# A change to a kernel

A Trainium2 kernel in Tile for eight cores. Each change is traced through the code before it is run; then its result is given, and at the end why.

## The inputs

From the reference program:

~~~python
D_MODEL = 1024
BATCH = 1
SEQ = 256
DEPTH = 2
N_A_LAYERS = max(1, DEPTH // 2)
N_B_LAYERS = DEPTH - N_A_LAYERS
D_RNN = D_MODEL
N_RG_BLOCKS = 8
RG_BW = D_RNN // N_RG_BLOCKS
CONV_WIDTH = 4
RG_C = 8.0
N_HEADS = 8
HEAD_DIM = 128
D_ATTN = N_HEADS * HEAD_DIM
MOBA_BLOCK = 256
MOBA_TOPK = 3
Q_CHUNK = 64
ROPE_THETA = 10000.0
EPS = 1e-6
NEG_INF = -1e30
kernel_name = "hawk_moba_yoco_hybrid"
_drawn_inputs = setup_float32
def setup_float32(seed: int = 0) -> dict:
    key = jax.random.key(0)
    ks = jax.random.split(key, 24)
    f32 = jnp.float32
    nA, nB = N_A_LAYERS, N_B_LAYERS
    def nrm(k, shape, scale):
        return jax.random.normal(k, shape, f32) * scale
    x = jax.random.normal(ks[0], (BATCH, SEQ, D_MODEL), f32)
    a_norm = 1.0 + nrm(ks[1], (nA, D_MODEL), 0.02)
    a_in_w = nrm(ks[2], (nA, D_MODEL, 2 * D_RNN), D_MODEL ** -0.5)
    a_conv_w = nrm(ks[3], (nA, CONV_WIDTH, D_RNN), CONV_WIDTH ** -0.5)
    a_conv_b = nrm(ks[4], (nA, D_RNN), 0.02)
    a_r_w = nrm(ks[5], (nA, N_RG_BLOCKS, RG_BW, RG_BW), RG_BW ** -0.5)
    a_r_b = nrm(ks[6], (nA, D_RNN), 0.02)
    a_i_w = nrm(ks[7], (nA, N_RG_BLOCKS, RG_BW, RG_BW), RG_BW ** -0.5)
    a_i_b = nrm(ks[8], (nA, D_RNN), 0.02)
    a_c = jax.random.uniform(ks[9], (nA, D_RNN), f32, 0.9, 0.999)
    a_base = a_c ** (1.0 / RG_C)
    a_lambda = jnp.log(a_base) - jnp.log1p(-a_base)
    a_out_w = nrm(ks[10], (nA, D_RNN, D_MODEL), D_RNN ** -0.5)
    kv_norm = 1.0 + nrm(ks[11], (D_MODEL,), 0.02)
    kv_w = nrm(ks[12], (D_MODEL, 2 * D_ATTN), D_MODEL ** -0.5)
    k_norm = 1.0 + nrm(ks[13], (HEAD_DIM,), 0.02)
    b_norm = 1.0 + nrm(ks[14], (nB, D_MODEL), 0.02)
    b_in_w = nrm(ks[15], (nB, D_MODEL, 2 * D_ATTN), D_MODEL ** -0.5)
    q_norm = 1.0 + nrm(ks[16], (nB, HEAD_DIM), 0.02)
    b_out_w = nrm(ks[17], (nB, D_ATTN, D_MODEL), D_ATTN ** -0.5)
    return {"x": x, "a_norm": a_norm, "a_in_w": a_in_w, "a_conv_w": a_conv_w, "a_conv_b": a_conv_b,
            "a_r_w": a_r_w, "a_r_b": a_r_b, "a_i_w": a_i_w, "a_i_b": a_i_b, "a_lambda": a_lambda,
            "a_out_w": a_out_w, "kv_norm": kv_norm, "kv_w": kv_w, "k_norm": k_norm,
            "b_norm": b_norm, "b_in_w": b_in_w, "q_norm": q_norm, "b_out_w": b_out_w}
def setup_float32(seed=0):
    import zlib
    import numpy as np
    out = dict(_drawn_inputs(seed))
    spreads = {}
    factors = {'a_norm': 6.02,
     'a_r_b': 8.0,
     'a_i_b': 8.0,
     'kv_norm': 8.0,
     'k_norm': 8.0,
     'b_norm': 8.0,
     'q_norm': 8.0}
    for name, (base, spread) in spreads.items():
        noise = np.random.default_rng([zlib.crc32(name.encode()), seed]).standard_normal(out[name].shape)
        drawn = base * np.exp(spread * noise) if base else spread * noise
        out[name] = __import__('jax').numpy.asarray(drawn.astype(out[name].dtype))
    for name, factor in factors.items():
        out[name] = (out[name] * factor).astype(out[name].dtype)
    return out
def setup_inputs():
    return {k: jnp.asarray(v).astype(jnp.bfloat16) for k, v in setup_float32(0).items()}
~~~

## The kernel

This version passes the check below. Lines that stand in the diff are not repeated here, as marked.

~~~python
import math
import numpy as np
import concourse.bass as bass
from concourse import mybir
BF = mybir.dt.bfloat16
HF = mybir.dt.float16
F32 = mybir.dt.float32
AF = mybir.ActivationFunctionType
ALU = mybir.AluOpType
P = 128
EPS = 1e-6
NEG = -1e30
RG_C = 8.0
SYNC = mybir.DependencyInfo(mybir.DependencyClass.Sync, mybir.DependencyReason.DATA)
def input_shard_spec():
    c = ("core_a", "core_b", "hbm")
    return {
        "a_conv_w": (None, None, c),
        "a_conv_b": (None, c),
        "a_r_w": (None, c, None, None),
        "a_r_b": (None, c),
        "a_i_w": (None, c, None, None),
        "a_i_b": (None, c),
        "a_lambda": (None, c),
        "a_out_w": (None, None, c),
        "b_out_w": (None, None, c),
    }
def rope_table():
    half = 64
    inv = 10000.0 ** (-np.arange(half, dtype=np.float32) / np.float32(half))
    ang = inv[:, None].astype(np.float32) * np.arange(256, dtype=np.float32)[None, :]
    ang = np.concatenate([ang, ang], axis=0)
    return np.stack([np.cos(ang), np.sin(ang)], axis=1).astype(np.float32)
def kernel(tc, ins, outs):
# ... lines 35 to 126 stand in the diff
    x2g = [st([P, 8, P], HF, f"x2g{t}") for t in range(2)]
    og = [st([P, P], HF, f"og{t}") for t in range(2)]
    ogg = [st([P, 8, P], HF, f"ogg{t}") for t in range(2)]
# ... lines 130 to 135 stand in the diff
        def gather(i, dst, src):
            inc = cc.remote_dma_broadcast_einops(
# ... lines 138 to 219 stand in the diff
        ti = st([P, 256], F32, "ti")
        tg = st([P, 2, P], F32, "tg")
# ... lines 222 to 230 stand in the diff
        V.tensor_tensor(w[:], a[:], a[:], ALU.mult)
        V.scalar_tensor_tensor(w[:], w[:], 1.0, tl[:], ALU.add, ALU.mult)
        for t in range(2):
            tt = slice(t * P, (t + 1) * P)
            S.activation(w[:, tt], w[:, tt], AF.Sqrt, scale=1.0 / 16)
        S.preload_act_table_set("natural_log_exp_and_others")
# ... lines 237 to 249 stand in the diff
            V.tensor_tensor_scan(
                hs[:, tt], a[:, tt], bt[:, tt],
                0.0 if t == 0 else hs[:, t * P - 1 : t * P], ALU.mult, ALU.add,
# ... lines 253 to 376 stand in the diff
                out[0, t * P : (t + 1) * P, :], obg[t][:].rearrange("p k n -> p (k n)")
            )
~~~

## The check

Each version is built for the chip and then run in the instruction-level simulator with its race detector on. The run must end, and the outputs must be finite and agree with the reference within bounds. A version can fail by a data race, a semaphore race, a deadlock, NaN or inf, wrong values, a read of memory that it has not written, or a refusal by the build. The simulator fills memory that was never written with NaN and refuses most reads of bytes that still belong to an earlier tile. Tile gives a tile its slot at its first write; tiles of one tag take their slots in the order in which the code first writes them, while other ready work may be reordered; a deadlock over slots is found when the kernel is built.

## Change 1, to the kernel above

~~~diff
--- before.py
+++ after.py
@@ -35,92 +35,17 @@
     nc = tc.nc
     tab_d = nc.inline_tensor(rope_table(), name="rope_tab")
     with tc.tile_pool(name="sb", bufs=1) as sb, tc.tile_pool(
-        name="ps", bufs=7, space=bass.MemoryType.PSUM
-    ) as pp, tc.tile_pool(name="psw", bufs=1, space=bass.MemoryType.PSUM) as pw:
+        name="ps", bufs=1, space=bass.MemoryType.PSUM
+    ) as pp:
         with tc.manual_schedule():
-            body(tc, nc, ins, outs[0], tab_d, sb, pp, pw)
-def body(tc, nc, ins, out, tab_d, sb, pp, pw):
-    def ps(shape, dt=F32):
-        return pp.tile(shape, dt, name="ps", tag="ps")
+            body(tc, nc, ins, outs[0], tab_d, sb, pp)
+def body(tc, nc, ins, out, tab_d, sb, pp):
+    def ps(bank, shape, dt=F32):
+        return pp.tile(shape, dt, name="ps_" + bank, tag=bank)
     def st(shape, dt, name):
         return sb.tile(shape, dt, name=name)
     V, S, G, PE, SY = nc.vector, nc.scalar, nc.gpsimd, nc.tensor, nc.sync
     x = ins["x"]
-    xt = [st([P, 1024], BF, f"x{t}") for t in range(2)]
-    wA = st([P, 2, 8, P], BF, "wA")
-    prmA = st([8, P], BF, "prmA")
-    prmB = st([8, P], BF, "prmB")
-    prmC = st([18, P], BF, "prmC")
-    rw = st([P, 2, P], BF, "rw")
-    SY.dma_start(xt[0][:], x[0, 0:P, :])
-    S.dma_start(prmA[:], ins["a_norm"][0].rearrange("(k p) -> k p", p=P))
-    SY.dma_start(xt[1][:], x[0, P : 2 * P, :])
-    SY.dma_start(prmB[0:4], ins["a_conv_w"][0])
-    acol = S.partition_id() * P
-    wa_src = ins["a_in_w"][0].rearrange("(k p) n -> p k n", p=P)
-    S.dma_start(wA[:, 0], wa_src[:, :, bass.ds(acol, P)])
-    SY.dma_start(rw[:, 0], ins["a_r_w"][0, 0])
-    SY.dma_start(rw[:, 1], ins["a_i_w"][0, 0])
-    for row, nm in ((4, "a_lambda"), (5, "a_r_b"), (6, "a_i_b"), (7, "a_conv_b")):
-        SY.dma_start(prmB[row : row + 1], ins[nm][:, :])
-    S.dma_start(wA[:, 1], wa_src[:, :, bass.ds(acol + 1024, P)])
-    S.preload_act_table_set("softplus")
-    col = SY.partition_id() * P
-    xc = st([P, 2, P], BF, "xc")
-    SY.dma_start(prmC[0:8], ins["kv_norm"].rearrange("(k p) -> k p", p=P))
-    SY.dma_start(prmC[8:16], ins["b_norm"][0].rearrange("(k p) -> k p", p=P))
-    SY.dma_start(prmC[16:17], ins["k_norm"][:].unsqueeze(0))
-    SY.dma_start(prmC[17:18], ins["q_norm"][:, :])
-    SY.dma_start(xc[:], x[0].rearrange("(t p) d -> p t d", p=P)[:, :, bass.ds(col, P)])
-    wAo = st([P, 8, P], BF, "wAo")
-    SY.dma_start(wAo[:], ins["a_out_w"][0].rearrange("(k p) n -> p k n", p=P))
-    W4r = st([P, 4, 8, P], BF, "W4r")
-    W4 = st([P, 4, 8, P], HF, "W4")
-    kv_src = ins["kv_w"].rearrange("(k p) n -> p k n", p=P)
-    b_src = ins["b_in_w"][0].rearrange("(k p) n -> p k n", p=P)
-    tab = st([P, 2, 256], F32, "tab")
-    SY.dma_start(W4r[:, 0], kv_src[:, :, bass.ds(col, P)])
-    SY.dma_start(tab[:], tab_d[:, :, :])
-    SY.dma_start(W4r[:, 1], b_src[:, :, bass.ds(col, P)])
-    ident = st([P, P], BF, "ident")
-    mask = st([P, P], BF, "mask")
-    rot = st([P, P], BF, "rot")
-    idh = st([P, P], HF, "idh")
-    ones = st([P, P], BF, "ones")
-    onef = st([P, 1], F32, "onef")
-    epsb = st([P, 1], F32, "epsb")
-    mhalf = st([P, 2], F32, "mhalf")
-    xbn = st([P, 4 + 256], HF, "xbn")
-    wrm = st([P, 512], BF, "wrm")
-    V.memset(ones[:], 1.0)
-    V.memset(wrm[:], 0.0)
-    V.memset(onef[:], 1.0)
-    V.memset(epsb[:], EPS)
-    V.memset(mhalf[:], -0.5)
-    V.memset(xbn[:, 0:4], 0.0)
-    G.memset(ident[:], 0.0)
-    G.affine_select(
-        ident[:], ident[:], pattern=[[-1, P]], base=0, channel_multiplier=1,
-        compare_op=ALU.not_equal, fill=1.0,
-    )
-    G.memset(mask[:], 0.0)
-    G.affine_select(
-        mask[:], mask[:], pattern=[[-1, P]], base=0, channel_multiplier=1,
-        compare_op=ALU.is_ge, fill=NEG,
-    )
-    G.memset(rot[:], 0.0)
-    G.affine_select(
-        rot[:], rot[:], pattern=[[-1, P]], base=-64, channel_multiplier=1,
-        compare_op=ALU.not_equal, fill=-1.0,
-    )
-    G.affine_select(
-        rot[:], rot[:], pattern=[[-1, P]], base=64, channel_multiplier=1,
-        compare_op=ALU.not_equal, fill=1.0,
-    )
-    wps = pw.tile([P, 512], F32, name="wps")
-    def warm(n, w=512):
-        for _ in range(n):
-            PE.matmul(wps[:, 0:w], ones[:], wrm[:, 0:w], start=True, stop=True)
     y = [st([P, P], HF, f"y{t}") for t in range(2)]
     yg = [st([P, 8, P], HF, f"yg{t}") for t in range(2)]
     x2b = [st([P, P], HF, f"x2b{t}") for t in range(2)]
@@ -130,6 +55,31 @@
     ob = [st([P, P], BF, f"ob{t}") for t in range(2)]
     obg = [st([P, 8, P], BF, f"obg{t}") for t in range(2)]
     bufs = yg + x2g + ogg + obg
+    xt = [st([P, 1024], BF, f"x{t}") for t in range(2)]
+    wA = st([P, 2, 8, P], BF, "wA")
+    prmA = st([8, P], BF, "prmA")
+    prmB = st([8, P], BF, "prmB")
+    prmC = st([18, P], BF, "prmC")
+    rw = st([P, 2, P], BF, "rw")
+    xc = st([P, 2, P], BF, "xc")
+    wAo = st([P, 8, P], BF, "wAo")
+    wBo = st([P, 8, P], BF, "wBo")
+    W4r = st([P, 4, 8, P], BF, "W4r")
+    W4 = st([P, 4, 8, P], HF, "W4")
+    tab = st([P, 2, 256], F32, "tab")
+    wa_src = ins["a_in_w"][0].rearrange("(k p) n -> p k n", p=P)
+    kv_src = ins["kv_w"].rearrange("(k p) n -> p k n", p=P)
+    b_src = ins["b_in_w"][0].rearrange("(k p) n -> p k n", p=P)
+    ident = st([P, P], BF, "ident")
+    mask = st([P, P], BF, "mask")
+    rot = st([P, P], BF, "rot")
+    idh = st([P, P], HF, "idh")
+    ones = st([P, P], BF, "ones")
+    onef = st([P, 1], F32, "onef")
+    mhalf = st([P, 2], F32, "mhalf")
+    epsb = st([P, 1], F32, "epsb")
+    xbn = st([P, 4 + 256], HF, "xbn")
+    wrm = st([P, 512], BF, "wrm")
     with tc.collective(
         replica_groups=[list(range(8))], shared_outs=[b[:] for b in bufs], sems=8
     ) as cc:
@@ -138,82 +88,141 @@
                 dst[:], src[:], remote_sem=cc.sems[i], repeat="R p f -> S p R f"
             )
             cc.wait_inc(cc.sems[i], inc, acquire=[dst[:]])
-            return cc.last_trigger
+        SY.dma_start(xt[0][:], x[0, 0:P, :])
+        S.preload_act_table_set("softplus")
+        S.dma_start(prmA[:], ins["a_norm"][0].rearrange("(k p) -> k p", p=P))
+        SY.dma_start(xt[1][:], x[0, P : 2 * P, :])
+        SY.dma_start(prmB[0:4], ins["a_conv_w"][0])
+        acol = S.partition_id() * P
+        S.dma_start(wA[:, 0], wa_src[:, :, bass.ds(acol, P)])
+        SY.dma_start(rw[:, 0], ins["a_r_w"][0, 0])
+        SY.dma_start(rw[:, 1], ins["a_i_w"][0, 0])
+        S.dma_start(wA[:, 1], wa_src[:, :, bass.ds(acol + 1024, P)])
+        col = SY.partition_id() * P
+        SY.dma_start(wAo[:], ins["a_out_w"][0].rearrange("(k p) n -> p k n", p=P))
+        SY.dma_start(W4r[:, 0], kv_src[:, :, bass.ds(col, P)])
+        SY.dma_start(W4r[:, 1], b_src[:, :, bass.ds(col, P)])
+        SY.dma_start(xc[:], x[0].rearrange("(t p) d -> p t d", p=P)[:, :, bass.ds(col, P)])
+        SY.dma_start(tab[:], tab_d[:, :, :])
+        SY.dma_start(W4r[:, 2, 0:4], b_src[:, 0:4, bass.ds(col + 1024, P)])
+        V.memset(ones[:], 1.0)
+        V.memset(wrm[:], 0.0)
+        V.memset(onef[:], 1.0)
+        V.memset(mhalf[:], -0.5)
+        V.memset(epsb[:], EPS)
+        V.memset(xbn[:, 0:4], 0.0)
+        G.memset(ident[:], 0.0)
+        G.affine_select(
+            ident[:], ident[:], pattern=[[-1, P]], base=0, channel_multiplier=1,
+            compare_op=ALU.not_equal, fill=1.0,
+        )
+        for row, nm in ((4, "a_lambda"), (5, "a_r_b"), (6, "a_i_b"), (7, "a_conv_b")):
+            G.dma_start(prmB[row : row + 1], ins[nm][:, :])
+        wps = ps("h", [P, 512])
+        def warm(n, w=512):
+            for _ in range(n):
+                PE.matmul(wps[:, 0:w], ones[:], wrm[:, 0:w], start=True, stop=True)
         warm(5)
         V.tensor_copy(idh[:], ident[:])
-        anp = ps([P, 8], BF)
-        PE.transpose(anp[:], prmA[:], ident[0:8, 0:8])
         an = st([P, 8], BF, "an")
-        V.tensor_copy(an[:], anp[:])
+        anf = st([P, 8], F32, "anf")
         xT = [st([P, 8, P], HF, f"xT{t}") for t in range(2)]
         ss = st([P, 2], F32, "ss")
         rs = st([P, 2], F32, "rs")
         dg = st([P, 2, P], HF, "dg")
-        rbc = st([P, 2, P], F32, "rbc")
-        rbc_ps = ps([P, 2, P])
         junk = st([P, 1024], BF, "junk")
-        for t in range(2):
-            xp = ps([P, 8, P], BF)
-            for k in range(8):
-                PE.transpose(xp[:, k], xt[t][:, k * P : (k + 1) * P], ident[:])
-            for h in range(2):
-                ks = slice(4 * h, 4 * h + 4)
-                V.tensor_tensor(
-                    xT[t][:, ks], xp[:, ks], an[:, ks].unsqueeze(2).to_broadcast([P, 4, P]), ALU.mult
-                )
-            S.activation(junk[:], xt[t][:], AF.Square, accum_out=ss[:, t : t + 1])
-        for t in range(2):
+        xp = [[ps("bcde"[2 * t + h], [P, 4, P], BF) for h in range(2)] for t in range(2)]
+        for k in range(8):
+            PE.transpose(xp[0][k // 4][:, k % 4], xt[0][:, k * P : (k + 1) * P], ident[:])
+            if k == 1:
+                anp = ps("a", [P, 8], BF)
+                PE.transpose(anp[:], prmA[:], ident[0:8, 0:8])
+        for k in range(8):
+            PE.transpose(xp[1][k // 4][:, k % 4], xt[1][:, k * P : (k + 1) * P], ident[:])
+        warm(2, 256)
+        def evac(t, h):
+            ks = slice(4 * h, 4 * h + 4)
+            V.tensor_tensor(
+                xT[t][:, ks], xp[t][h][:], an[:, ks].unsqueeze(2).to_broadcast([P, 4, P]), ALU.mult
+            )
+        def rstd(t):
             tt = slice(t, t + 1)
             V.tensor_scalar(ss[:, tt], ss[:, tt], 1.0 / 1024, EPS, ALU.mult, ALU.add)
             G.tensor_tensor(rs[:, tt], ss[:, tt], mhalf[:, tt], ALU.pow)
-        prB = ps([P, 8], BF)
-        PE.transpose(prB[:], prmB[:], ident[0:8, 0:8])
+        V.tensor_copy(an[:], anp[:])
+        V.tensor_copy(anf[:], anp[:])
+        evac(0, 0)
+        evac(0, 1)
+        for t in range(2):
+            S.activation(junk[:], xt[t][:], AF.Square, accum_out=ss[:, t : t + 1])
+        rstd(0)
+        evac(1, 0)
+        rstd(1)
+        V.tensor_scalar(dg[:, 0], ident[:], rs[:, 0:1], None, ALU.mult)
+        V.tensor_tensor(
+            xT[1][:, 4:6], xp[1][1][:, 0:2], an[:, 4:6].unsqueeze(2).to_broadcast([P, 2, P]), ALU.mult
+        )
+        for k in (6, 7):
+            S.activation(xT[1][:, k], xp[1][1][:, k - 4], AF.Copy, scale=anf[:, k : k + 1])
+        prB = ps("a", [P, 8], BF)
         prb = st([P, 8], F32, "prb")
         prh = st([P, 8], BF, "prh")
-        xb_ps = ps([P, 2, P])
-        for t in range(2):
-            for k in range(8):
-                PE.matmul(xb_ps[:, t], wA[:, 0, k], xT[t][:, k], start=k == 0, stop=k == 7)
-        for t in range(2):
-            V.tensor_scalar(dg[:, t], ident[:], rs[:, t : t + 1], None, ALU.mult)
-            PE.matmul(rbc_ps[:, t], ones[:], dg[:, t], start=True, stop=True)
+        rbc_ps = ps("f", [P, 2, P])
+        xb_ps = ps("g", [P, 2, P])
+        for k in range(8):
+            PE.matmul(xb_ps[:, 0], wA[:, 0, k], xT[0][:, k], start=k == 0, stop=k == 7)
+        PE.transpose(prB[:], prmB[:], ident[0:8, 0:8])
+        PE.matmul(rbc_ps[:, 0], ones[:], dg[:, 0], start=True, stop=True)
+        for k in range(8):
+            PE.matmul(xb_ps[:, 1], wA[:, 0, k], xT[1][:, k], start=k == 0, stop=k == 7)
+        V.tensor_copy(prh[:], prB[:])
+        V.tensor_scalar(dg[:, 1], ident[:], rs[:, 1:2], None, ALU.mult)
+        PE.matmul(rbc_ps[:, 1], ones[:], dg[:, 1], start=True, stop=True)
         V.tensor_copy(prb[:], prB[:])
-        V.tensor_copy(prh[:], prB[:])
+        rwk = st([P, 3, 4, P], HF, "rwk")
+        for k in range(4):
+            V.tensor_scalar(rwk[:, 0, k], rw[:, 0], prb[:, k : k + 1], None, ALU.mult)
+        rbc = st([P, 2, P], F32, "rbc")
+        sp = st([P, 1], F32, "sp")
         S.copy(rbc[:], rbc_ps[:])
-        sp = st([P, 1], F32, "sp")
         S.activation(sp[:], prb[:, 4:5], AF.Softplus, scale=-1.0)
         S.preload_act_table_set("exp_and_others")
-        rwk = st([P, 3, 4, P], HF, "rwk")
-        cwb = prh[:, 0:4].unsqueeze(2).to_broadcast([P, 4, P])
-        V.tensor_tensor(rwk[:, 0], rw[:, 0].unsqueeze(1).to_broadcast([P, 4, P]), cwb, ALU.mult)
         V.tensor_tensor(
             xbn[:, 4:260].rearrange("p (t f) -> p t f", t=2), xb_ps[:], rbc[:], ALU.mult
         )
-        ri_ps = ps([P, 2, 256])
-        cv_ps = ps([P, 256])
-        gb_ps = ps([P, 2])
-        for k in range(4):
-            PE.matmul(ri_ps[:, 0], rwk[:, 0, k], xbn[:, 1 + k : 257 + k], start=k == 0, stop=k == 3)
+        for k in range(4):
+            G.tensor_scalar(rwk[:, 2, k], ident[:], prb[:, k : k + 1], None, ALU.mult)
+        ri_ps = ps("b", [P, 2, 256])
+        gb_ps = ps("a", [P, 2])
         for g in range(2):
             PE.matmul(gb_ps[:, g : g + 1], rw[:, g], prh[:, 7:8], start=True, stop=True)
+        for k in range(4):
+            PE.matmul(ri_ps[:, 0], rwk[:, 0, k], xbn[:, 1 + k : 257 + k], start=k == 0, stop=k == 3)
         gb = st([P, 2], F32, "gb")
-        nsp4 = st([P, 2], F32, "nsp4")
+        sp4 = st([P, 1], F32, "sp4")
         V.tensor_tensor(gb[:], gb_ps[:], prb[:, 5:7], ALU.add)
         V.tensor_scalar(gb[:], gb[:], 0.5, None, ALU.mult)
-        V.tensor_scalar(nsp4[:, 0:1], sp[:], -RG_C / 2, None, ALU.mult)
-        V.tensor_scalar(nsp4[:, 1:2], sp[:], RG_C / 2, None, ALU.mult)
-        V.tensor_tensor(rwk[:, 1], rw[:, 1].unsqueeze(1).to_broadcast([P, 4, P]), cwb, ALU.mult)
-        V.tensor_tensor(rwk[:, 2], ident[:].unsqueeze(1).to_broadcast([P, 4, P]), cwb, ALU.mult)
-        for k in range(4):
-            PE.matmul(ri_ps[:, 1], rwk[:, 1, k], xbn[:, 1 + k : 257 + k], start=k == 0, stop=k == 3)
-        g_ps = ps([P, 2, P])
+        V.tensor_scalar(sp4[:], sp[:], RG_C / 2, None, ALU.mult)
+        for k in range(4):
+            V.tensor_scalar(rwk[:, 1, k], rw[:, 1], prb[:, k : k + 1], None, ALU.mult)
+        ii_ps = ps("c", [P, 256])
+        for k in range(4):
+            PE.matmul(ii_ps[:], rwk[:, 1, k], xbn[:, 1 + k : 257 + k], start=k == 0, stop=k == 3)
+        g_ps = ps("d", [P, 2, P])
+        cv_ps = ps("e", [P, 256])
         for t in range(2):
             for k in range(8):
                 PE.matmul(g_ps[:, t], wA[:, 1, k], xT[t][:, k], start=k == 0, stop=k == 7)
         for k in range(4):
             PE.matmul(cv_ps[:], rwk[:, 2, k], xbn[:, 1 + k : 257 + k], start=k == 0, stop=k == 3)
+        for row, nm in ((0, "kv_norm"), (8, "b_norm")):
+            src = ins[nm][:] if nm == "kv_norm" else ins[nm][0]
+            G.dma_start(prmC[row : row + 8], src.rearrange("(k p) -> k p", p=P))
+        G.dma_start(prmC[16:17], ins["k_norm"][:].unsqueeze(0))
+        G.dma_start(prmC[17:18], ins["q_norm"][:, :])
         gn = st([P, 2, P], F32, "gn")
         tr = st([P, 256], F32, "tr")
+        u = st([P, 256], F32, "u")
         a = st([P, 256], F32, "a")
         tl = st([P, 256], F32, "tl")
         w = st([P, 256], F32, "w")
@@ -222,9 +231,10 @@
         bt = st([P, 256], F32, "bt")
         hs = st([P, 256], F32, "hs")
         S.activation(tr[:], ri_ps[:, 0], AF.Tanh, bias=gb[:, 0:1], scale=0.5)
-        S.activation(a[:], tr[:], AF.Exp, bias=nsp4[:, 0:1], scale=nsp4[:, 0:1])
-        S.activation(tl[:], tr[:], AF.Tanh, bias=nsp4[:, 1:2], scale=nsp4[:, 1:2])
-        S.activation(ti[:], ri_ps[:, 1], AF.Tanh, bias=gb[:, 1:2], scale=0.5)
+        V.tensor_scalar(u[:], tr[:], 1.0, sp4[:], ALU.add, ALU.mult)
+        S.activation(ti[:], ii_ps[:], AF.Tanh, bias=gb[:, 1:2], scale=0.5)
+        S.activation(a[:], u[:], AF.Exp, scale=-1.0)
+        S.activation(tl[:], u[:], AF.Tanh)
         V.tensor_tensor(gn[:], g_ps[:], rbc[:], ALU.mult)
         S.activation(tg[:], gn[:], AF.Tanh, scale=0.5)
         S.preload_act_table_set("sqrt_and_others")
@@ -237,13 +247,16 @@
         V.tensor_scalar(bt[:], cv_ps[:], prb[:, 7:8], None, ALU.add)
         V.scalar_tensor_tensor(bt[:], ti[:], 1.0, bt[:], ALU.add, ALU.mult)
         V.scalar_tensor_tensor(gn[:], tg[:], 1.0, gn[:], ALU.add, ALU.mult)
-        prC = ps([P, 18], BF)
+        warm(12)
+        prC = ps("a", [P, 18], BF)
         PE.transpose(prC[:], prmC[:], ident[0:18, 0:18])
-        prc = st([P, 18], BF, "prc")
-        prf = st([P, 2], F32, "prf")
+        prc = st([P, 18], F32, "prc")
         V.tensor_copy(prc[:], prC[:])
-        V.tensor_copy(prf[:, 0:1], prC[:, 16:17])
-        V.tensor_scalar(prf[:, 1:2], prC[:, 17:18], 1.0 / math.sqrt(P), None, ALU.mult)
+        V.tensor_scalar(prc[:, 17:18], prc[:, 17:18], 1.0 / math.sqrt(P), None, ALU.mult)
+        x2p = [ps("eg"[t], [P, P]) for t in range(2)]
+        for t in range(2):
+            PE.matmul(x2p[t][:], xc[:, t], ident[:], start=True, stop=False)
+        warm(6)
         for t in range(2):
             tt = slice(t * P, (t + 1) * P)
             V.tensor_tensor(bt[:, tt], bt[:, tt], w[:, tt], ALU.mult)
@@ -253,124 +266,222 @@
             )
             yi = V.tensor_tensor(y[t][:], hs[:, tt], gn[:, t], ALU.mult)
             gather(t, yg[t], y[t])
-        d = SY.dma_start(W4r[:, 2], kv_src[:, :, bass.ds(col + 1024, P)])
+        d = SY.dma_start(W4r[:, 2, 4:8], b_src[:, 4:8, bass.ds(col + 1024, P)])
         tc.add_manual_dep(d.ins, yi.ins.name, SYNC, reason="send first")
-        def fold(z, c0):
-            V.tensor_tensor(
-                W4[:, z], W4r[:, z], prc[:, c0 : c0 + 8].unsqueeze(2).to_broadcast([P, 8, P]), ALU.mult
-            )
-        CG = [st([P, 2, P], F32, f"CG{t}") for t in range(2)]
-        SG = [st([P, 2, P], F32, f"SG{t}") for t in range(2)]
-        for t in range(2):
+        G.memset(mask[:], 0.0)
+        G.affine_select(
+            mask[:], mask[:], pattern=[[-1, P]], base=0, channel_multiplier=1,
+            compare_op=ALU.is_ge, fill=NEG,
+        )
+        G.memset(rot[:], 0.0)
+        G.affine_select(
+            rot[:], rot[:], pattern=[[-1, P]], base=-64, channel_multiplier=1,
+            compare_op=ALU.not_equal, fill=-1.0,
+        )
+        G.affine_select(
+            rot[:], rot[:], pattern=[[-1, P]], base=64, channel_multiplier=1,
+            compare_op=ALU.not_equal, fill=1.0,
+        )
+        def foldv(z, k, c0):
+            V.tensor_scalar(W4[:, z, k], W4r[:, z, k], prc[:, c0 + k : c0 + k + 1], None, ALU.mult)
+        def folds(z, k, c0):
+            S.activation(W4[:, z, k], W4r[:, z, k], AF.Copy, scale=prc[:, c0 + k : c0 + k + 1])
+        for k in range(8):
+            foldv(0, k, 0)
+        for k in range(8):
+            folds(1, k, 8)
+        for t in range(2):
+            for k in range(8):
+                PE.matmul(x2p[t][:], wAo[:, k], yg[t][:, k], start=False, stop=k == 7)
+            if t == 0:
+                warm(2)
+            xi = S.copy(x2b[t][:], x2p[t][:])
+            gather(2 + t, x2g[t], x2b[t])
+        for k in range(8):
+            foldv(2, k, 8)
+        d = SY.dma_start(W4r[:, 3], kv_src[:, :, bass.ds(col + 1024, P)])
+        tc.add_manual_dep(d.ins, xi.ins.name, SYNC, reason="send first")
+        SY.dma_start(wBo[:], ins["b_out_w"][0].rearrange("(k p) n -> p k n", p=P))
+        warm(4)
+        def pair(shape, dt, nm):
+            return [st(shape, dt, f"{nm}{t}") for t in range(2)]
+        sq = pair([P, 8, P], HF, "sq")
+        usq = pair([P, 2, P], BF, "usq")
+        t1 = pair([P, 2, P], HF, "t1")
+        t2 = pair([P, 2, P], HF, "t2")
+        mes = pair([P, P], BF, "mes")
+        rr = pair([P, 2, P], F32, "rr")
+        rxb = pair([P, P], F32, "rxb")
+        kqn = pair([P, 2, P], HF, "kqn")
+        ve = pair([P, P], HF, "ve")
+        gx = pair([P, P], F32, "gx")
+        ge = pair([P, P], F32, "ge")
+        gs = pair([P, P], F32, "gs")
+        mx = pair([P, 1], F32, "mx")
+        den = pair([P, 1], F32, "den")
+        rd = pair([P, 1], F32, "rd")
+        rx = pair([P, 1], F32, "rx")
+        pr = pair([P, 2, P], HF, "pr")
+        dp = pair([P, P], HF, "dp")
+        pT = pair([P, 2, P], HF, "pT")
+        kq = [ps("ba"[t], [P, 2, P]) for t in range(2)]
+        ms, un, rp, gv, sc, pp_, op = ([None, None] for _ in range(7))
+        def mm_kq(t, z):
+            for k in range(8):
+                PE.matmul(kq[t][:, z], W4[:, z, k], x2g[t][:, k], start=k == 0, stop=k == 7)
+        def do_sq(t):
+            V.tensor_tensor(sq[t][:], x2g[t][:], x2g[t][:], ALU.mult)
+        def mm_ms(t):
+            ms[t] = ps("ch"[t], [P, P + 1])
+            for k in range(8):
+                PE.matmul(ms[t][:, 0:P], ones[:], sq[t][:, k], start=k == 0, stop=k == 7)
+        def do_mes(t):
+            V.tensor_scalar(mes[t][:], ms[t][:, 0:P], EPS / 1024, EPS * EPS, ALU.mult, ALU.add)
+        def do_usq(t):
+            S.activation(usq[t][:], kq[t][:], AF.Square)
+        def do_t(t, dst, c):
             for z in range(2):
-                for T, c in ((CG, 0), (SG, 1)):
-                    G.tensor_scalar(
-                        T[t][:, z], tab[:, c, t * P : (t + 1) * P], prf[:, z : z + 1], None, ALU.mult
-                    )
-        fold(0, 0)
-        fold(1, 8)
-        for t in range(2):
-            x2p = ps([P, P])
-            PE.matmul(x2p[:], xc[:, t], ident[:], start=True, stop=False)
-            warm(4)
-            for k in range(8):
-                PE.matmul(x2p[:], wAo[:, k], yg[t][:, k], start=False, stop=k == 7)
-            xi = S.copy(x2b[t][:], x2p[:])
-            gather(2 + t, x2g[t], x2b[t])
-        fold(2, 0)
-        d = SY.dma_start(W4r[:, 3], b_src[:, :, bass.ds(col + 1024, P)])
-        tc.add_manual_dep(d.ins, xi.ins.name, SYNC, reason="send first")
-        wBo = st([P, 8, P], BF, "wBo")
-        SY.dma_start(wBo[:], ins["b_out_w"][0].rearrange("(k p) n -> p k n", p=P))
-        warm(5)
-        kqn = [st([P, 2, P], HF, f"kqn{t}") for t in range(2)]
-        ve = [st([P, P], HF, f"ve{t}") for t in range(2)]
-        gs = [st([P, P], F32, f"gs{t}") for t in range(2)]
-        for t in range(2):
-            sq = st([P, 8, P], HF, f"sq{t}")
-            V.tensor_tensor(sq[:], x2g[t][:], x2g[t][:], ALU.mult)
-            kq = ps([P, 2, P])
-            for z in range(2):
-                for k in range(8):
-                    PE.matmul(kq[:, z], W4[:, z, k], x2g[t][:, k], start=k == 0, stop=k == 7)
-            msb = ps([P, P])
-            for k in range(8):
-                PE.matmul(msb[:], ones[:], sq[:, k], start=k == 0, stop=k == 7)
-            usq = st([P, 2, P], BF, f"usq{t}")
-            S.activation(usq[:], kq[:], AF.Square)
-            t1 = st([P, 2, P], HF, f"t1{t}")
-            t2 = st([P, 2, P], HF, f"t2{t}")
-            mes = st([P, P], BF, f"mes{t}")
-            V.tensor_tensor(t1[:], kq[:], CG[t][:], ALU.mult)
-            V.tensor_tensor(t2[:], kq[:], SG[t][:], ALU.mult)
-            V.tensor_scalar(mes[:], msb[:], EPS / 1024, EPS * EPS, ALU.mult, ALU.add)
-            un = ps([P, 2, P])
-            PE.matmul(un[:], ones[:], usq[:], start=True, stop=False)
-            PE.matmul(un[:], ones[:], mes[:].unsqueeze(1).to_broadcast([P, 2, P]), start=False, stop=True)
-            rr = st([P, 2, P], F32, f"rr{t}")
-            S.activation(rr[:], un[:], AF.Ln, scale=1.0 / P)
-            S.activation(rr[:], rr[:], AF.Exp, scale=-0.5)
-            rp = ps([P, 2, P])
-            PE.matmul(rp[:], ident[:], t1[:], start=True, stop=False)
-            PE.matmul(rp[:], rot[:], t2[:], start=False, stop=True)
-            V.tensor_tensor(kqn[t][:], rp[:], rr[:], ALU.mult)
-            if t == 0:
-                fold(3, 8)
-            gv = ps([P, 2, P])
-            rxb = st([P, P], F32, f"rxb{t}")
-            S.activation(rxb[:], msb[:], AF.Ln, scale=1.0 / 1024, bias=epsb[:])
-            S.activation(rxb[:], rxb[:], AF.Exp, scale=-0.5)
-            for k in range(8):
-                PE.matmul(gv[:, 1], x2g[t][:, k], W4[:, 2, k], start=k == 0, stop=k == 7)
+                V.scalar_tensor_tensor(
+                    dst[t][:, z], kq[t][:, z], prc[:, 16 + z : 17 + z],
+                    tab[:, c, t * P : (t + 1) * P], ALU.mult, ALU.mult,
+                )
+        def mm_un(t):
+            un[t] = ps("dc"[t], [P, 2, P])
+            PE.matmul(un[t][:], ones[:], mes[t][:].unsqueeze(1).to_broadcast([P, 2, P]), start=True, stop=False)
+            PE.matmul(un[t][:], ones[:], usq[t][:], start=False, stop=True)
+        def do_rr(t):
+            S.activation(rr[t][:], un[t][:], AF.Ln, scale=1.0 / P)
+            S.activation(rr[t][:], rr[t][:], AF.Exp, scale=-0.5)
+        def do_rx(t):
+            S.activation(rxb[t][:], ms[t][:, 0:P], AF.Ln, scale=1.0 / 1024, bias=epsb[:])
+            S.activation(rxb[t][:], rxb[t][:], AF.Exp, scale=-0.5)
+        def mm_rp(t):
+            rp[t] = ps("e", [P, 2, P])
+            PE.matmul(rp[t][:], ident[:], t1[t][:], start=True, stop=False)
+            PE.matmul(rp[t][:], rot[:], t2[t][:], start=False, stop=True)
+        def do_kqn(t):
+            V.tensor_tensor(kqn[t][:], rp[t][:], rr[t][:], ALU.mult)
+        def mm_rx(t):
+            PE.matmul(ms[t][:, P : P + 1], rxb[t][0:1, :], onef[0:1, :], start=True, stop=True)
+        def mm_g(t):
+            gv[t] = ps("fb"[t], [P, 2, P])
+            for k in range(8):
+                PE.matmul(gv[t][:, 0], W4[:, 2, k], x2g[t][:, k], start=k == 0, stop=k == 7)
+        def mm_v(t):
+            for k in range(8):
+                PE.matmul(gv[t][:, 1], x2g[t][:, k], W4[:, 3, k], start=k == 0, stop=k == 7)
+        def mm_sc(t):
             n = t + 1
-            sc = ps([P, 256])
-            PE.matmul(sc[:, t * P : n * P], ident[:], mask[:], start=True, stop=False)
-            PE.matmul(sc[:, t * P : n * P], kqn[t][:, 1], kqn[t][:, 0], start=False, stop=True)
+            sc[t] = ps("gc"[t], [P, 2, P])
+            PE.matmul(sc[t][:, t], ident[:], mask[:], start=True, stop=False)
+            PE.matmul(sc[t][:, t], kqn[t][:, 1], kqn[t][:, 0], start=False, stop=True)
             if t:
-                PE.matmul(sc[:, 0:P], kqn[t][:, 1], kqn[0][:, 0], start=True, stop=True)
-            rxp = ps([P, 1])
-            PE.matmul(rxp[:], rxb[0:1, :], onef[0:1, :], start=True, stop=True)
-            for k in range(8):
-                PE.matmul(gv[:, 0], W4[:, 3, k], x2g[t][:, k], start=k == 0, stop=k == 7)
-            mx = st([P, 1], F32, f"mx{t}")
-            V.reduce_max(mx[:], sc[:, 0 : n * P], axis=mybir.AxisListType.X, negate=True)
-            pr = st([P, 2, P], HF, f"pr{t}")
-            den = st([P, 1], F32, f"den{t}")
+                PE.matmul(sc[t][:, 0], kqn[t][:, 1], kqn[0][:, 0], start=True, stop=True)
+        def do_mx(t):
+            V.reduce_max(
+                mx[t][:], sc[t][:, 0 : t + 1].rearrange("p j f -> p (j f)"),
+                axis=mybir.AxisListType.X, negate=True,
+            )
+        def do_p(t):
             S.activation(
-                pr[:, 0:n].rearrange("p j f -> p (j f)"), sc[:, 0 : n * P], AF.Exp,
-                bias=mx[:], accum_out=den[:],
-            )
-            rx = st([P, 1], F32, f"rx{t}")
-            V.tensor_copy(rx[:], rxp[:])
-            S.activation(ve[t][:], gv[:, 1], AF.Copy, scale=rx[:])
-            gx = st([P, P], F32, f"gx{t}")
-            ge = st([P, P], F32, f"ge{t}")
-            rd = st([P, 1], F32, f"rd{t}")
-            dp = st([P, P], HF, f"dp{t}")
-            V.reciprocal(rd[:], den[:])
-            V.tensor_scalar(dp[:], idh[:], rd[:], None, ALU.mult)
-            pT_ps = ps([P, 2, P])
-            for j in range(n):
-                PE.matmul(pT_ps[:, j], pr[:, j], dp[:], start=True, stop=True)
-            pT = st([P, 2, P], HF, f"pT{t}")
-            V.tensor_copy(pT[:, 0:n], pT_ps[:, 0:n])
-            V.tensor_tensor(gx[:], gv[:, 0], rxb[:], ALU.mult)
-            G.tensor_scalar(ge[:], gx[:], -80.0, None, ALU.max)
-            S.activation(ge[:], ge[:], AF.Exp, scale=-1.0)
-            S.activation(ge[:], ge[:], AF.Ln, bias=1.0)
-            S.activation(ge[:], ge[:], AF.Exp, scale=-1.0)
-            G.tensor_tensor(gs[t][:], gx[:], ge[:], ALU.mult)
-            op = ps([P, P])
-            for j in range(n):
-                PE.matmul(op[:], ve[j][:], pT[:, j], start=j == 0, stop=j == n - 1)
-            V.tensor_tensor(og[t][:], op[:], gs[t][:], ALU.mult)
+                pr[t][:, 0 : t + 1], sc[t][:, 0 : t + 1], AF.Exp, bias=mx[t][:], accum_out=den[t][:]
+            )
+        def do_dp(t):
+            V.reciprocal(rd[t][:], den[t][:])
+            V.tensor_scalar(dp[t][:], idh[:], rd[t][:], None, ALU.mult)
+        def mm_pT(t):
+            pp_[t] = ps("da"[t], [P, 2, P])
+            for j in range(t + 1):
+                PE.matmul(pp_[t][:, j], pr[t][:, j], dp[t][:], start=True, stop=True)
+        def do_pT(t):
+            V.tensor_copy(pT[t][:, 0 : t + 1], pp_[t][:, 0 : t + 1])
+        def do_gx(t):
+            V.tensor_tensor(gx[t][:], gv[t][:, 0], rxb[t][:], ALU.mult)
+            V.tensor_scalar(ge[t][:], gx[t][:], -80.0, None, ALU.max)
+        def do_ge(t):
+            S.activation(ge[t][:], ge[t][:], AF.Exp, scale=-1.0)
+            S.activation(ge[t][:], ge[t][:], AF.Ln, bias=1.0)
+            S.activation(ge[t][:], ge[t][:], AF.Exp, scale=-1.0)
+        def do_gs(t):
+            V.tensor_tensor(gs[t][:], gx[t][:], ge[t][:], ALU.mult)
+        def do_rxc(t):
+            V.tensor_copy(rx[t][:], ms[t][:, P : P + 1])
+        def do_ve(t):
+            S.activation(ve[t][:], gv[t][:, 1], AF.Copy, scale=rx[t][:])
+        def mm_pv(t):
+            op[t] = ps("ge"[t], [P, P])
+            for j in range(t + 1):
+                PE.matmul(op[t][:], ve[j][:], pT[t][:, j], start=j == 0, stop=j == t)
+        def do_og(t):
+            V.tensor_tensor(og[t][:], op[t][:], gs[t][:], ALU.mult)
             gather(4 + t, ogg[t], og[t])
-        for t in range(2):
-            fp = ps([P, P])
-            PE.matmul(fp[:], x2b[t][:], idh[:], start=True, stop=False)
-            for k in range(8):
-                PE.matmul(fp[:], ogg[t][:, k], wBo[:, k], start=False, stop=k == 7)
-            S.copy(ob[t][:], fp[:])
+        do_sq(0)
+        mm_kq(0, 0)
+        mm_ms(0)
+        mm_kq(0, 1)
+        do_mes(0)
+        do_usq(0)
+        do_t(0, t1, 0)
+        do_t(0, t2, 1)
+        mm_kq(1, 0)
+        mm_un(0)
+        do_rr(0)
+        mm_kq(1, 1)
+        mm_rp(0)
+        do_rx(0)
+        do_sq(1)
+        do_kqn(0)
+        mm_ms(1)
+        do_usq(1)
+        mm_sc(0)
+        mm_g(0)
+        mm_rx(0)
+        do_t(1, t1, 0)
+        do_mx(0)
+        do_rxc(0)
+        do_p(0)
+        do_mes(1)
+        do_t(1, t2, 1)
+        mm_un(1)
+        do_rr(1)
+        do_dp(0)
+        mm_rp(1)
+        mm_pT(0)
+        do_rx(1)
+        do_gx(0)
+        do_ge(0)
+        do_pT(0)
+        for k in range(8):
+            foldv(3, k, 0)
+        do_kqn(1)
+        mm_v(0)
+        mm_sc(1)
+        do_mx(1)
+        do_p(1)
+        do_gs(0)
+        do_ve(0)
+        mm_g(1)
+        mm_v(1)
+        mm_pv(0)
+        do_og(0)
+        mm_rx(1)
+        do_dp(1)
+        do_rxc(1)
+        do_gx(1)
+        do_ve(1)
+        do_ge(1)
+        mm_pT(1)
+        do_pT(1)
+        do_gs(1)
+        mm_pv(1)
+        do_og(1)
+        fp = [ps("fb"[t], [P, P]) for t in range(2)]
+        for t in range(2):
+            PE.matmul(fp[t][:], x2b[t][:], idh[:], start=True, stop=False)
+        for t in range(2):
+            for k in range(8):
+                PE.matmul(fp[t][:], ogg[t][:, k], wBo[:, k], start=False, stop=k == 7)
+            S.copy(ob[t][:], fp[t][:])
             gather(6 + t, obg[t], ob[t])
         for t in range(2):
             SY.dma_start(
~~~

### Trace

1. The diff, hunk by hunk.
- Pools: `ps` with `bufs=7` plus `psw` become one PSUM pool with `bufs=1`; `ps(bank, ...)` uses tags a to h.
- Loads, memsets and selects leave the top of `body`. The gather buffers are declared first, and the loads now sit inside `tc.collective`.
- `gather` loses its return value.
- Front: `xp` becomes four half tiles in b, c, d, e; the `xT` evacuation is split between V and S; `prB`, `rbc_ps`, `xb_ps`, `ri_ps`, `ii_ps`, `g_ps`, `cv_ps` get fixed banks; `prmB` rows and `prmC` load from G.
- Gates: `nsp4` is replaced by `sp4` and `u`.
- Middle: `prc` becomes F32; folds go per k; W4 index 2 becomes gate and 3 becomes V; `mask` and `rot` are built later.
- Attention: split into helpers called in a hand-set interleaving; `CG` and `SG` are dropped.
- Tail: `fp` in f and b.

2. Space. Tags a to h with `bufs=1` make 8 slots. The largest tiles are `wps` [P,512] F32 = 2048 bytes and `ri_ps` [P,2,256] F32 = 2048 bytes, each exactly one bank. Eight banks of 2 KiB is all of PSUM, with nothing over. SBUF's largest tiles are `W4r` and `W4` at 8 KiB each, far from the limit.

3. Could a tag's next tile be written in code before the last read of its predecessor? That would be a slot cycle if that read also depends on the new write, or is queued on its engine behind something that does.
- a: `anp` (read by the `an` and `anf` copies), `prB` (`prh`, `prb`), `gb_ps` (the `gb` add), `prC` (the `prc` copy), `kq[1]`, `pp_[1]`. The last reader of `kq[1]` is `do_t(1, t2, 1)`, which stands before `mm_pT(1)`.
- b: `xp[0][0]` (`evac(0, 0)`), `ri_ps` (`tr`), `kq[0]` (last `do_t(0, t2, 1)`), `gv[1]` at `mm_g(1)`, `fp[1]` after `do_gx(1)` and `do_ve(1)`.
- c: `xp[0][1]`, `ii_ps` (`ti`), `ms[0]`, `un[1]`, `sc[1]`. `ms[0]` is read last by `do_rxc(0)`, and `mm_un(1)` comes four calls later. `do_rr(1)` precedes `mm_sc(1)`.

4. The remaining tags.
- d: `xp[1][0]`, `g_ps` (`gn`), `un[0]` (`do_rr(0)`), `pp_[0]`.
- e: `xp[1][1]`, whose last readers are the S copies for k = 6, 7; `cv_ps` (first `bt` line); `x2p[0]`; `rp[0]`; `rp[1]`; `op[1]`. `do_kqn(0)` precedes `mm_rp(1)`, and `do_kqn(1)` precedes `mm_pv(1)`.
- f: `rbc_ps`, `gv[0]`, `fp[0]`.
- g: `xb_ps`, `x2p[1]`, `sc[0]`, `op[0]`; `do_p(0)` precedes `mm_pv(0)`.
- h: `wps`, last written by the `warm(4)` after the `wBo` load, then `ms[1]`; no warm follows `mm_ms(1)`.
Every dependence points backward in code order, so in-order engines cannot form a cycle over slots.

5. Does a `start=True` destroy an open group in its bank? The Trainium skill says that such a matmul clears the written bits of the whole bank in its quadrants, though not the data. `kq[0]`: z = 0 runs k = 0..7 to its stop before z = 1 starts. `ms[0]` column P starts only after columns 0:P have stopped. `gv[t]` gate ends before V starts. `sc[1][:, 1]` takes mask and then scores, stops, and only then does `[:, 0]` start. `x2p[0]` and `x2p[1]` stay open together, but in e and g, while `warm` hits h. `fp[0]` and `fp[1]` are open together in f and b. No group loses its bits.

6. S and V both read `xp[1][1]` in bank e: V takes `[:, 0:2]`, S takes index 2 and then 3. The Trainium skill counts two engines reading one bank and quadrant together as a collision. It is one tile, and Tile orders same-bank accesses of two engines within a tensor, so the pair is serialized. `mm_rx(0)` writing `ms[0]` after `do_rx(0)` and `do_mes(0)` falls under the same ordering.

7. Reads before writes. `ri_ps[:, 1]` is never written; the only reader takes `ri_ps[:, 0]`. `sc[0][:, 1]` is unwritten; `do_mx(0)` and `do_p(0)` take `0 : 1`. `pp_[0]` likewise. `xbn[:, 0:4]` is cleared; slices run from 1:257 at k = 0 to 4:260 at k = 3. `W4r[:, 2]` arrives as 0:4 and 4:8, both from `b_src` at `col + 1024`, before `foldv(2, k, 8)`. `W4r[:, 3]` comes from `kv_src` before `foldv(3, k, 0)`. `prmC` rows 0..7, 8..15, 16, 17 are all loaded before its transpose. `rot` and `mask` are built before `mm_rp(0)` and `mm_sc(0)`.

8. Weight meaning. `mm_g` uses `W4[:, 2, k]`, gate with `b_norm`; `mm_v` uses `W4[:, 3, k]`, V with `kv_norm`. The swap is consistent on both sides.

9. Gate arithmetic. `u = (tr + 1) * sp4` with `sp4` = 4·sp. Then `exp(-u)` equals the old `exp(-4·sp·tr - 4·sp)`, and `tanh(u)` equals the old `tl`. RoPE: `kq * prc[:, 16 + z] * tab` equals `kq * CG`, with column 17 scaled by 1/sqrt(128) beforehand. Values agree.

10. Operands. `do_t` has one PSUM tensor, one SBUF tensor and an F32 [P,1] scalar. `do_kqn`, `do_gx` and `do_og` each have one PSUM tensor. G's compute touches SBUF only: `ident`, `ss`, `mhalf`, `rs`, `prb`, `rwk`, `mask`, `rot`. `do_p` now passes a [P, t+1, P] view with `accum_out`; the Trainium skill says the accumulator adds results along the free dim, and the view is contiguous. For t = 1, is `den` the sum of 256 values? Nothing printed splits it per row, and a [P,1] output leaves room for one sum.

11. Queues and tables. SY blocks on `yi` and then `xi`; every load wanted earlier was issued before. G carries `prmB`, the pow, `rwk[:, 2]` and `prmC` ahead of the first gather, none needing a later result. The removed `return cc.last_trigger` has no user. Softplus, exp, sqrt and log-exp preloads precede their functions; Tanh `tg` precedes the sqrt preload. The body of `tc.collective` is not shown, and the printed lines put each gather in the same order on all cores.

12. Forecast: every bank handover has its last read before the next first write, groups stay intact, and values match. The riskiest new access is the reuse of bank c by `un[1]` while `ms[0]` still carries its rx column; `do_rxc(0)` placed before `mm_un(1)` closes it. The 3-D `accum_out` is the small residue. A pass is expected.

Verdict before the run: it passes the check (chance of passing: 83 in 100).

### Result

The version passed the check.

## Why change 1 passed

A near version deadlocked:

~~~text
concourse.bass_interp.DeadlockException: Deadlock detected!
Tile ps_c_580 (needed by I-581, InstMatmult from kernel.py::350) is waiting for a slot of tag 'c' of pool 'ps' (bufs=1); all of that tag's slots are held by ps_c_499.
If the tiles on a line above must be live at the same time, raise bufs= for their tag or give some of them another tag.
Core 0, ins I-582, InstMatmult from kernel.py::351 deadlocked waiting for instruction I-581, InstMatmult from kernel.py::350 to start in instruction I-582
Core 0, ins I-583, InstActivation from kernel.py::353 deadlocked waiting for instruction I-582, InstMatmult from kernel.py::351 to complete in instruction I-583
[cut]
~~~

From that version to this one:

~~~diff
--- before.py
+++ after.py
@@ -405,6 +405,7 @@
         def do_gs(t):
             V.tensor_tensor(gs[t][:], gx[t][:], ge[t][:], ALU.mult)
+        def do_rxc(t):
+            V.tensor_copy(rx[t][:], ms[t][:, P : P + 1])
         def do_ve(t):
-            V.tensor_copy(rx[t][:], ms[t][:, P : P + 1])
             S.activation(ve[t][:], gv[t][:, 1], AF.Copy, scale=rx[t][:])
         def mm_pv(t):
@@ -438,4 +439,5 @@
         do_t(1, t1, 0)
         do_mx(0)
+        do_rxc(0)
         do_p(0)
         do_mes(1)
@@ -465,4 +467,5 @@
         mm_rx(1)
         do_dp(1)
+        do_rxc(1)
         do_gx(1)
         do_ve(1)
~~~

Bank c is the narrowest handover. With `bufs=1`, `un[1]` (`ps("dc"[t], ...)`) can take that slot only after the last read of `ms[0]` (`ps("ch"[t], ...)`), which still holds the rx column. `do_rxc(0)`, called between `do_mx(0)` and `do_p(0)`, reads that column before `mm_un(1)` in code order. Its input comes from `mm_rx(0)`, earlier still, so nothing it needs lies behind `un[1]`.

The near version kept `V.tensor_copy(rx[t][:], ms[t][:, P : P + 1])` inside `do_ve`, and `do_ve(0)` comes well after `mm_un(1)`. V would first have to pass `do_pT(0)`, which needs `mm_pT(0)`, queued on PE behind the blocked `mm_un(1)`; `do_kqn(1)` also needs `rr[1]`, which needs `un[1]`. So the copy could not run and the slot was never freed.

The message says ps_c_580 waits for tag 'c', held by ps_c_499. It names neither variable, but its lines do. Counted from the last hunk header of change 1 (`+266`), lines 350 and 351 are the two matmuls of `mm_un`, and 353 is the first activation of `do_rr`; the repair changes nothing above line 405. The tile that `mm_un` writes under tag 'c' is `un[1]`, and the tile before it under that tag is `ms[0]`.

The rule, from the code's `bufs=1` and the message: a tag's next tile waits for the release of its predecessor, so the predecessor's last reader must not queue behind that tile's dependents.

The trace in hindsight. The forecast was right. Step 3 decided it: it lists bank c as `xp[0][1]`, `ii_ps`, `ms[0]`, `un[1]`, `sc[1]` and places `do_rxc(0)` four calls before `mm_un(1)`. The recount agrees: `do_p(0)`, `do_mes(1)`, `do_t(1, t2, 1)`, `mm_un(1)`. Step 12 named this same handover as the riskiest, and the near version's deadlock supports that choice. Step 11 rested partly on the body of `tc.collective`, which is not shown. The pass settles, for the simulator, the doubt over `accum_out` on a 3-D view in step 10. The shared bank e of step 6 rests on Tile's ordering of two engines in one bank. Neither was run on a chip.

To carry over. When PSUM tiles get fixed single-slot tags and the engine order is set by hand, list each tag's tiles in order and check that the last reader of each, even a one-column copy inside a later helper, is issued before the next tile's first write and before anything on its engine that depends on that write.
